# A change to a kernel

A Trainium2 kernel in raw Bass. Each change is traced through the code before it is run; then its result is given, and at the end why.

## The inputs

From the reference program:

~~~python
D_MODEL = 1024
BATCH = 1
SEQ = 256
DEPTH = 1
D_MIX = D_MODEL
N_MIXERS = 4
GROUP_W = D_MIX // N_MIXERS
HEAD_DIM = 64
N_HEADS_GROUP = GROUP_W // HEAD_DIM
QK_SCALE = HEAD_DIM ** -0.5
POOL_WINDOWS = (2, 4, 8, 16)
POOL_CH = GROUP_W // len(POOL_WINDOWS)
MAX_WINDOW = 16
RWKV_DECAY_LORA = 64
RWKV_A_LORA = 64
RWKV_GATE_LORA = 128
RWKV_COLS = 3 * GROUP_W + RWKV_DECAY_LORA + RWKV_A_LORA + RWKV_GATE_LORA
RWKV_GN_EPS = 64e-5
GLA_GATE_LORA = 16
GLA_GATE_TAU = 16.0
GLA_COLS = 4 * GROUP_W + GLA_GATE_LORA
CHUNK = 64
D_IN = GROUP_W + 4 * GROUP_W + RWKV_COLS + GLA_COLS
D_FF = 2816
NORM_EPS = 1e-6
GATE_FLOOR = 1e-30
DEPTH_2 = 2
GRID_W = 64
NA_HEADS = 16
NA_HEAD_DIM = D_MODEL // NA_HEADS
NA_WIN_H = 8
NA_WIN_W = 16
MLA_HEADS = 16
MLA_Q_LORA = D_MODEL // 4
MLA_KV_LORA = D_MODEL // 8
MLA_NOPE = 64
MLA_ROPE = 32
MLA_V = 64
ROPE_THETA = 10000.0
Q_BLOCK = 128
FFN_DIM = 2816
N_EXPERTS = 8
TOP_K = 2
EXPERT_DIM = 1792
_drawn_inputs = setup_inputs
def setup_inputs(seed=0):
    out = dict(first_inputs(seed))
    for name, value in second_inputs(seed + 1).items():
        if name != "x":
            out[name + "_2"] = value
    return out
def setup_inputs(seed=0):
    import zlib
    import numpy as np
    out = dict(_drawn_inputs(seed))
    spreads = {}
    factors = {'pool_b': 6.183,
     'rwkv_k_k': 3.78,
     'rwkv_ln_b': 8.0,
     'na_rpb_2': 4.934,
     'mla_q_norm_2': 8.0,
     'mla_kv_norm_2': 8.0,
     'final_norm_2': 5.563}
    for name, (base, spread) in spreads.items():
        noise = np.random.default_rng([zlib.crc32(name.encode()), seed]).standard_normal(out[name].shape)
        drawn = base * np.exp(spread * noise) if base else spread * noise
        out[name] = __import__('jax').numpy.asarray(drawn.astype(out[name].dtype))
    for name, factor in factors.items():
        out[name] = (out[name] * factor).astype(out[name].dtype)
    return out
~~~

## The kernel

This version passes the check below. Parts that the changes do not touch are left out, as marked.

~~~python
from itertools import zip_longest
from contextlib import ExitStack
import numpy as np
import concourse.bass as bass
from concourse import mybir
F32 = mybir.dt.float32
F32R = mybir.dt.float32r
BF16 = mybir.dt.bfloat16
U32 = mybir.dt.uint32
ALU = mybir.AluOpType
ACT = mybir.ActivationFunctionType
AX_X = mybir.AxisListType.X
P = 128
T = 256
D = 1024
KT = D // P
NB = T // P
# ... lines 18 to 23 left out
G = 256
GT = G // P
HD = 64
# ... lines 27 to 32 left out
ADA_W = 384
ADA_UNITS = 2 * 6 * D // ADA_W
MODS = 6 * KT
AH = 16
GRID = 64
ROWS = T // GRID
WIN_H, WIN_W = 8, 16
QL, ROPE, QH = 256, 32, 96
EPS = 1e-6
GN_EPS = 64e-5
# ... lines 43 to 53 left out
for _name, _n in VECTORS:
    VEC[_name] = sum(VECTORS[i][1] for i in range(len(VEC)))
def shape_constants():
    s, t = np.arange(P)[:, None], np.arange(P)[None, :]
    e = np.arange(EXPERTS)
    main = {"ident": s == t, "ones": np.ones((P, P)),
            "earlier": np.broadcast_to((e[None, :] < e[:, None]).reshape(1, -1), (P, EXPERTS * EXPERTS)),
            "triangle": s <= t, "iota": np.broadcast_to(t + 1.0, (P, P)), "headsum": s // HD == t // HD}
# ... lines 62 to 70 left out
    w = np.array([2, 4, 8, 16])[(np.arange(GT)[None, :] * 2 + np.arange(P)[:, None] // 64)]
    count = np.minimum(np.arange(T)[None, None, :] + 1, w[:, :, None])
    main["invcount"] = (np.float32(1) / count.astype(np.float32)).reshape(P, GT * T)
    main["chunkkeep"] = np.broadcast_to((np.arange(T) % RCHUNK != 0)[None, :], (P, T))
    j, q = np.arange(P)[:, None] % GRID, np.arange(P)[None, :]
    k, first = np.arange(T)[None, :] % GRID, np.clip(j - WIN_W // 2, 0, GRID - WIN_W)
    attn = {"window": np.concatenate([GRID - 1 - q % GRID == j,
                                      np.where((k >= first) & (k < first + WIN_W), 0.0, NEG)], axis=1)}
    n = ROPE // 4
    inv = (np.float32(10000.0) ** (-np.arange(n, dtype=np.float32) / np.float32(n))).astype(np.float32)
# ... lines 81 to 98 stand in the diff
            where[name] = (at, a.shape[1])
            at += a.shape[1]
        return np.ascontiguousarray(np.concatenate([a.astype(np.float32) for a in parts.values()], 1)), where
    return pack(main), pack(attn)
class Lane:
    def __init__(self, sem):
        self.sem, self.n, self.queue, self.seen = sem, 0, [], {}
    def mark(self):
        return (self.sem, self.n)
    def wait(self, *marks):
        for m in marks:
            if m is None:
                continue
            sem, value = m
            if value > 0 and self.seen.get(sem.name, 0) < value:
                self.seen[sem.name] = value
                self.queue.append(lambda e, s=sem, v=value: e.wait_ge(s, v))
    def step(self, make, *after):
        self.wait(*after)
        self.n += 1
        self.queue.append(lambda e: make(e).then_inc(self.sem, 1))
        return self.mark()
# ... lines 121 to 130 left out
def build_program(nc, a, out):
    (_, MAIN), (_, ATT) = shape_constants()
    stack = ExitStack()
    with stack:
        def sb(name, shape, dt=F32, ctx=stack):
            return ctx.enter_context(nc.sbuf_tensor("sb_" + name, shape, dt))
        def sem(name):
            return stack.enter_context(nc.semaphore(name))
        bank = [stack.enter_context(nc.psum_tensor(f"bank{i}", [P, 512], F32)) for i in range(8)]
# ... lines 140 to 151 left out
        rstd = sb("rstd", [P, 2, T])
        sil = sb("sil", [P, 2, T])
        ada_raw = sb("ada_raw", [P, KT, ADA_W])
# ... lines 155 to 163 left out
        spare = ada_raw[:, :, :].rearrange("p k n -> p (k n)")
        late = cst[:, MAIN["headsum"][0]:]
        def C(name, p0=0, p1=P):
            at, n = MAIN[name]
            return cst[p0:p1, at:at + n]
        def V(name, i=0, p0=0, p1=P):
            return vec[p0:p1, VEC[name] + i:VEC[name] + i + 1]
        ident, ones = C("ident"), C("ones")
        def dma(lane, dst, src, name, *after):
            s = sem("in_" + name)
            lane.wait(*after)
            lane.queue.append(lambda e: e.dma_start(dst, src).then_inc(s, 16))
            return (s, 16)
# ... lines 177 to 179 left out
        def meet():
            release()
            for l in (pe, act, dve, pool):
                l.wait(*scratch_free[0])
            return scratch_free[0]
# ... lines 185 to 189 left out
        turn = [0]
# ... lines 191 to 200 left out
        act.wait(*m_eps)
        for l in (pe, dve, pool):
            l.wait(got_main)
# ... lines 204 to 206 left out
        def high(e, s, n):
            e.wait_ge(s_raw[s], 16 * n + 16)
            e.wait_ge(s_used[s], n + 1)
            e.activation(whi[s][:, :], raw[s][:, :], ACT.Copy).then_inc(s_hi[s], 1)
# ... lines 211 to 213 left out
        def fetch(src):
            if split_ahead and src is not None and split_ahead[0][2] is src:
                s, nth, _ = split_ahead.pop(0)
# ... lines 217 to 238 left out
        def square_sum(src, tiles, dst, *after):
            marks = []
            buf = lambda k: (sil if k % 4 < 2 else sq)[:, k % 2, :]
            for k in range(tiles):
                mine = (after[k],) if len(after) == tiles else after
                m = act.step(lambda e, k=k: e.activation(buf(k), src(k), ACT.Square),
                             *mine, marks[k - 4] if k >= 4 else None)
                marks.append(pe.step(lambda e, k=k: e.matmul(dst, ones, buf(k),
                                                             start=k == 0, stop=k == tiles - 1), m))
            return marks[-1]
        def inv_root(dst, src, scale, eps, *after):
            bias = epss[:, 0:1] if eps == EPS else epss[:, 1:2]
            m = act.step(lambda e: e.activation(dst, src, ACT.Sqrt, bias=bias, scale=scale), *after)
            return dve.step(lambda e: e.reciprocal(dst, dst), m)
# ... lines 253 to 264 left out
        s_turned, s_xn, s_high, s_low = (sem("xn_" + n) for n in ("turned", "scaled", "high", "low"))
# ... lines 266 to 274 left out
        def advance(acc, form, row=None, m_row=None, scale_row=None, m_scale=None, end=False):
# ... lines 276 to 282 left out
            def v_add(e, i):
# ... lines 284 to 286 left out
                if form == "half":
                    e.scalar_tensor_tensor(dst, src, 0.5, dst, ALU.mult, ALU.add).then_inc(s_sum, 1)
                elif form == "plain":
                    e.tensor_tensor(dst, src, dst, ALU.add).then_inc(s_sum, 1)
                else:
# ... lines 292 to 296 left out
                    e.tensor_tensor(dst, t, dst, ALU.add).then_inc(s_sum, 1)
            def v_part(e, b):
                e.wait_ge(s_sq, 4 * q0 + 2 * b + 1)
                e.tensor_scalar(part[:, b:b + 1], sums[:, b, 0:1], EPS, None, ALU.add).then_inc(s_part, 1)
# ... lines 301 to 325 left out
            def a_square(e, i):
                b, f = HALVES[i]
                if adds:
                    at = i + 1
                    if scale_row is not None and i == 3:
                        at += 2
                    e.wait_ge(s_sum, s0 + at)
# ... lines 333 to 338 left out
            def a_root(e, b):
                e.wait_ge(s_part, NB * q0 + b + 1)
                e.wait_ge(s_sq, 4 * q0 + 2 * b + 2)
                e.activation(root[:, b:b + 1], sums[:, b, 1:2], ACT.Sqrt, bias=part[:, b:b + 1]).then_inc(s_root, 1)
# ... lines 343 to 351 left out
            at = s0 + adds
# ... lines 353 to 356 left out
        def spread(added, gain, shift, keep, act_at=(), dve_at=()):
# ... lines 358 to 373 left out
            def act_alone(e):
                for i in range(2):
                    e.wait_ge(s_turned, t0 + i + 1)
                    for k in (i, i + 4):
                        e.activation(xn[:, k, :], tile(k), ACT.Identity, scale=gain(k), bias=shift(k)).then_inc(s_half_act, 1)
            def dve_alone(e):
                for i in range(2):
                    e.wait_ge(s_turned, t0 + i + 3)
                    for k in (i + 2, i + 6):
                        e.tensor_scalar(xn[:, k, :], tile(k), gain(k), shift(k), ALU.mult, ALU.add).then_inc(s_half_dve, 1)
# ... lines 384 to 422 left out
        s_ada_raw, s_ada, s_chain, s_adr = sem("ada_landed"), sem("ada_partial"), sem("ada_chain"), sem("ada_summed")
# ... lines 424 to 426 left out
        def ffn(w, n, ada_first, ada_n, parts, following, ada_after=None, weight=None, rolled=False, prelude=None, halved=None,
# ... lines 428 to 455 left out
            def sp_ada(e, j):
                if ada_first + j:
                    e.wait_ge(s_ada, ada_first + j)
                e.dma_start(ada_raw[:, :, :], a["ada"][ada_first + j]).then_inc(s_ada_raw, 16)
            def a_hhi(e, j):
# ... lines 461 to 463 left out
                e.activation(hbuf(j)[0][:, :, :], h[:, :, :], ACT.Copy).then_inc(s_hhi, 1)
# ... lines 465 to 484 left out
            def v_ada(e, j, ks):
# ... lines 486 to 490 left out
                for k in ks:
# ... lines 492 to 497 left out
                    l.then_inc(s_ada if k == KT - 1 else s_chain, 1)
            def p_ada(e, j):
                g = ada_first + j
                e.wait_ge(s_ada, g + 1)
                for i in range(ADA_W // P):
                    at = g * (ADA_W // P) + i
# ... lines 504 to 659 left out
        def linear(chunks, evac, parts, following, between=None):
# ... lines 661 to 682 left out
            got = [fetch(src) for src, _ in chunks[:2]]
            for c, (_, form) in enumerate(chunks):
                s, nth = got[c]
                slots.append(s)
                pe.wait((s_lo[s], nth + 2), marks[c - 3] if c >= 3 else None)
# ... lines 688 to 737 left out
        def fork(flag, m_flag, fits, general):
            lanes = (sp, act, dve, pe, pool)
            for l in lanes:
                l.wait(m_flag)
# ... lines 742 to 764 left out
        def gate_rows(wanted):
# ... lines 766 to 768 left out
            def follow(i):
                n = i // 2
                if i % 2 == 0 and n < len(pieces):
                    layer, part_, dst, f = pieces[n]
                    at = part_ * KT + 4 * f
# ... lines 774 to 781 left out
                if i % 2 == 0 and 0 < n <= len(pieces):
                    _, _, dst, f = pieces[n - 1]
# ... lines 784 to 786 left out
        env = dict(locals())
# ... lines 788 to 797 left out
        turn[0], uses[0] = 1, 1
# ... lines 799 to 801 left out
        def open_high(e, i):
            if i == 0:
                e.wait_ge(s_half[0], 16)
                e.activation(whi[0][:, 0:HALF], raw[0][:, 0:HALF], ACT.Copy).then_inc(s_half[1], 1)
            else:
                e.wait_ge(s_raw[0], 16)
                e.activation(whi[0][:, HALF:], raw[0][:, HALF:], ACT.Copy).then_inc(s_hi[0], 1)
# ... lines 809 to 824 left out
        dve.wait(m_cact)
# ... lines 826 to 828 left out
        for l in (pe, act, dve, pool):
            l.wait(got_cst)
# ... lines 831 to 839 left out
        def take_mod(layer, pieces):
# ... lines 841 to 846 left out
            act.wait(mt)
            dve.wait(mt)
# ... lines 849 to 856 left out
        def keep_row(e, m=m):
            e.wait_ge(*m[-1])
            e.activation(flat_xn[:, 0:D], spare[:, D:2 * D], ACT.Copy).then_inc(s_kept, 1)
# ... lines 860 to 865 left out
        (A_, na, _), (B_, nb, _) = split_ahead
# ... lines 867 to 869 left out
        with ExitStack() as ctx:
            row = spare[:, 2 * D:3 * D]
            R = router(env, ctx, m_row2, m)
            def dense():
                comb, mc = combination(env, R)
                act.wait(R["low"], (R["gathered"][1], 4))
                dve.wait(R["low"])
                parts = split_xn(m)
                for l in (pe, dve):
                    l.wait(mc)
# ... lines 880 to 898 left out
def token_mixer(env, m_in):
    a, sb, bank, pe, act, dve, pool = (env[n] for n in ("a", "sb", "bank", "pe", "act", "dve", "pool"))
    C, V, ident, ones, dma, meet = (env[n] for n in ("C", "V", "ident", "ones", "dma", "meet"))
    linear, square_sum, inv_root, rstd, y = (env[n] for n in ("linear", "square_sum", "inv_root", "rstd", "xn"))
    with ExitStack() as outer:
# ... lines 904 to 926 left out
        spare = env["ada_raw"][:, :, :].rearrange("p k n -> p (k n)")
        two = lambda z: z.rearrange("p (k t) -> p k t", k=GT)
# ... lines 929 to 939 left out
        for l in (pe, act, dve):
            l.wait(m_zero[-1])
        pe.wait(w_lora[3], w_lora[4])
        dve.wait(m_unit)
# ... lines 944 to 976 left out
        def gated_attention(bufs, banks, q, k, g, v_id, dst, gate_scale, m_g, m_q, m_k):
# ... lines 978 to 997 left out
            def decay(n):
                e_, qz = ex[n % 2], qd[n % 2].rearrange("p k t -> p (k t)")
                lo, hi, _ = parts_of(n)
                m3 = AC(e_, e_, ACT.Exp, *apart[n], scale=gate_scale)
                m4 = TT(pool, hi(qz), hi(e_), hi(qf), ALU.mult, m3, m_q(), read.get(n - 2))
                ready[n] = (TT(dve, lo(e_), lo(e_), lo(kf), ALU.mult, m3, m_k()), m4)
            def pairs(n):
# ... lines 1005 to 1007 left out
                for ti in range(GT):
                    for blk in range(NB if w < P else 1):
                        tb = blk if w < P else 1
# ... lines 1011 to 1017 left out
            def collect(n):
                w = levels[n]
                for hh in range(2):
                    src = b_sc[hh][:, :].rearrange("p (i b t) -> p i b t", i=GT, b=NB)
                    if w < P:
                        mask = (C(f"level{w}") if w else ident).bitcast(U32)
                        mask = mask.rearrange("p (i b t) -> p i b t", i=1, b=1).broadcast_to([P, GT, NB, P])
# ... lines 1025 to 1058 left out
        hq, hf, hi_, hg = (p[:, 2 * i:2 * i + 2, :] for i in (1, 2, 3, 4))
# ... lines 1060 to 1084 left out
        def hgrn_tail():
            ms = square_sum(lambda k: hq[:, k, :], GT, bank[4][:, 0:T], own["done"])
            yield
            mr = inv_root(rstd3[:, 0, :], bank[4][:, 0:T], 1.0 / G, EPS, ms)
# ... lines 1089 to 1092 left out
        def gla():
# ... lines 1094 to 1103 left out
            m3 = STT(tmp2, gate2, -1.0, gate2, ALU.mult, ALU.min, m2)
# ... lines 1105 to 1111 left out
        def gla_tail():
            yield
            mr = head_rstd(rstd2, gq, tmp2, 5, 1.0 / HD, EPS, lent["done"])
# ... lines 1115 to 1123 left out
        for _ in zip_longest(*streams):
            pass
        for l in (pe, act, dve, pool):
            l.wait(*held.values(), *w_lora, *w_pool)
# ... lines 1128 to 1131 left out
        with ExitStack() as c3:
# ... lines 1133 to 1159 left out
            for i in range(8):
                m3 = STT(rw[:, i, :], sh[:, i, :], V("rwkv_mu", i), rw[:, i, :], ALU.mult, ALU.add, m1, m2)
# ... lines 1162 to 1193 left out
            dve.wait(lent["end"])
# ... lines 1195 to 1230 left out
            spare = env["ada_raw"][:, :, :].rearrange("p k n -> p (k n)").rearrange("p (i n t) -> p i n t", n=4, t=P)
# ... lines 1232 to 1239 left out
            outs = {}
            def bc(z, n):
                return z.rearrange("p (n t) -> p n t", n=1).broadcast_to([P, n, P])
            def tile_stages(ti):
# ... lines 1244 to 1251 left out
                for blk in range(NB):
# ... lines 1253 to 1256 left out
                    for hh in range(2):
                        m3 = MM(bc_[:, hh * P:(hh + 1) * P], qr[:, ti, 0, hh, ts], bp[:, ti, ts], True, True, free[2])
# ... lines 1259 to 1279 left out
                mr = act.step(lambda e: e.activation(yy[:, :, HD:P], zs, ACT.Copy), mz, m_it)
# ... lines 1281 to 1301 left out
                for n, (hh, blk) in enumerate(probs):
                    ts = slice(blk * P, (blk + 1) * P)
                    mq_ = MM(bb_[hs(hh), ts], yy[:, n, 0:HD], arbt[:, n, :], True, True, my)
# ... lines 1305 to 1309 left out
                for c in (0, 2, 1):
                    if c == 1:
                        pe.wait(m2)
# ... lines 1313 to 1354 left out
            mr = head_rstd(rstd[:, :, :], oo[:, :, :], tmp[:, :, :], 6, 1.0 / HD, GN_EPS, m1)
            for i in range(GT):
                m1 = STT(oo[:, i, :], oo[:, i, :], V("rwkv_ln_w", i), rstd[:, i, :], ALU.mult, ALU.mult, mr)
                m1 = STT(oo[:, i, :], oo[:, i, :], V("rwkv_ln_b", i), r[:, i, :], ALU.add, ALU.add, m1)
                m_rwkv = TT(dve, r[:, i, :], oo[:, i, :], y[:, 4 + i, :], ALU.mult, m1)
            meet()
        env["sp"].wait(m_gat, m_win)
        for j, t0 in enumerate((0, 2, 10, 18)):
# ... lines 1363 to 1367 left out
    step, n = ap.ap[-1]
    return bass.AP(tensor=ap.tensor, offset=ap.offset + step * (n - 1), ap=[*ap.ap[:-1], [-step, n]])
def attend(env, ctx, tag, scores, values, scale, bias, m_ready, follow, mask=None, order=None):
    sb, bank, pe, act, dve, pool = (env[n] for n in ("sb", "bank", "pe", "act", "dve", "pool"))
    ident, y = env["ident"], env["xn"]
    s = [env["h"], env["sil"], sb(f"s2_{tag}", [P, NB, T], ctx=ctx)]
    pt = [env["rstd"], sb(f"pt_{tag}", [P, NB, T], ctx=ctx)]
    mx = sb(f"mx_{tag}", [P, AH, 4], ctx=ctx)
    m_exp, m_nrm, m_pv, m_tr, m_out = {}, {}, {}, {}, {}
    m_sread, m_tread = {}, {}
    def softmax(i):
        sb_, bk = s[i % 3], bank[i % 2]
# ... lines 1380 to 1388 stand in the diff
                    sb_[:, q, :], bk[:, q * T:(q + 1) * T], bias[:, q, i, :], 1.0, -3e38, ALU.add, ALU.max,
                    mx[:, i, q:q + 1]), m, m_tr.get(i - 3))
            src = sb_[:, :, :]
        else:
            src = bk[:, :].rearrange("p (q t) -> p q t", q=NB)
            m1 = dve.step(lambda e: e.reduce_max(mx[:, i, 0:2], src, AX_X), m)
        m1 = dve.step(lambda e: e.tensor_scalar(mx[:, i, 0:2], mx[:, i, 0:2], -scale, None, ALU.mult), m1)
        m_sread[i] = m1
        for q in range(NB):
            m_exp[i] = act.step(lambda e, q=q: e.activation(sb_[:, q, :], src[:, q, :], ACT.Exp, bias=mx[:, i, q:q + 1],
                                                            scale=scale, accum_out=mx[:, i, 2 + q:3 + q]),
                                m1, m_tr.get(i - 3))
        if bias is None:
            m_sread[i] = m_exp[i]
    def normalised(i):
        m3 = dve.step(lambda e: e.reciprocal(mx[:, i, 2:4], mx[:, i, 2:4]), m_exp[i])
        for q in range(NB):
            m3 = pool.step(lambda e, q=q: e.tensor_scalar(s[i % 3][:, q, :], s[i % 3][:, q, :], mx[:, i, 2 + q:3 + q],
                                                          None, ALU.mult), m3)
        m_nrm[i] = m3
    def transposed(i):
        bk = bank[2 + i % 2]
        for kb in range(NB):
            for q in range(NB):
                m = pe.step(lambda e, kb=kb, q=q: e.transpose(bk[:, kb * T + q * P:kb * T + (q + 1) * P],
# ... lines 1414 to 1418 left out
    def weigh(i):
        hp, bk = i % 2 * HD, bank[4 + i // 2 % 2]
        for kb in range(NB):
# ... lines 1422 to 1440 left out
def neighbourhood(env, early, m_in):
    a, sb, bank, act, dve, pool = (env[n] for n in ("a", "sb", "bank", "act", "dve", "pool"))
    dma, meet, linear = (env[n] for n in ("dma", "meet", "linear"))
    assert ROWS <= WIN_H
    (_, _), (_, att) = shape_constants()
    with ExitStack() as ctx:
# ... lines 1447 to 1450 left out
        bias = sb("na_bias", [P, NB, AH, ROWS, GRID], ctx=ctx)
        win = sb("na_win", [P, P + T], ctx=ctx)
        mask = sb("na_mask", [P, P + T], BF16, ctx=ctx)
        got_bias = env["sem"]("in_bias")
        def load_bias(e, j):
# ... lines 1456 to 1458 left out
            if j % 2 and j < 8:
                q4 = j // 2
                e.dma_start(bias[:, q4 // 2, q4 % 2 * 8:q4 % 2 * 8 + 8, :, :],
                            a["na_bias"][:, q4 // 2, q4 % 2 * 8:q4 % 2 * 8 + 8, :, :]).then_inc(got_bias, 16)
        early["bias"] = load_bias
        at = att["window"][0]
        got_win = dma(pool, win[:, :], a["att"][:, at:at + P + T], "window", *marks)
        m_mask = pool.step(lambda e: e.tensor_copy(mask[:, :], win[:, :]), got_win)
        m_b = (got_bias, 64)
# ... lines 1468 to 1474 left out
        def evac_v(c, b, m):
            dst = v[:, :, c * CW:(c + 1) * CW]
            return act.step(lambda e: e.activation(dst, b[:, :].rearrange("p (b n) -> p b n", b=NB), ACT.Copy), m)
        ch = env["chunks"]
        m1 = linear([(w, "channels") for w in ch["na_qk"]] + [(w, "tokens") for w in ch["na_v"]],
                    lambda c, b, m: evac_qk(c, b, m) if c < 8 else evac_v(c - 8, b, m), m_in, ch["na_o"][:2])
        meet()
        def scores(i, qb):
            hp = i % 2 * HD
            return q[hp:hp + HD, i // 2, qb * P:(qb + 1) * P], k[hp:hp + HD, i // 2, :]
# ... lines 1485 to 1491 stand in the diff
    return env["project"](ch["na_o"], m, env["first"]["ffn3"]), kept[3]
def latent(env, m_in):
    a, sb, bank, pe, act, dve, pool = (env[n] for n in ("a", "sb", "bank", "pe", "act", "dve", "pool"))
    dma, meet, linear, V, y = (env[n] for n in ("dma", "meet", "linear", "V", "xn"))
    square_sum, inv_root, rstd = (env[n] for n in ("square_sum", "inv_root", "rstd"))
# ... lines 1497 to 1598 stand in the diff
def router(env, ctx, m_row, parts):
    a, sb, sem, bank, pe, act, dve, pool = (env[n] for n in ("a", "sb", "sem", "bank", "pe", "act", "dve", "pool"))
    dma, C, ident, ones, xn, xhi, xlo = (env[n] for n in ("dma", "C", "ident", "ones", "xn", "xhi", "xlo"))
    E = EXPERTS
    marks = env["scratch_free"][0]
    wr = sb("wr", [P, KT, E], ctx=ctx)
    pr = sb("pr", [P, NB, E], ctx=ctx)
    st = sb("rst", [P, NB], ctx=ctx)
    gt = sb("rgt", [P, NB, E, E], ctx=ctx)
    eq = sb("req", [P, NB, E, E], ctx=ctx)
# ... lines 1609 to 1619 left out
    plain = [env[n][:, :, :].rearrange("p k t -> p (k t)") for n in ("h", "sil", "sq", "rstd")]
    (r_logit, r_turned, r_taken, r_pos, r_total, r_exp, r_high, r_plain, r_low, r_scr, r_less, r_rank, r_pick, r_flag,
     r_ghi, r_glo) = (sem("router_" + n) for n in (
        "logits", "turned", "taken", "positions", "totals", "exp", "high", "plain", "low", "tables", "less", "ranks",
        "picks", "flag", "gathered_high", "gathered_low"))
    got = dma(pool, wr[:, :, :], a["router"], "router", *marks)
    def pe_route(e):
        e.wait_ge(*got)
# ... lines 1628 to 1637 left out
        before = C("triangle")
# ... lines 1639 to 1645 left out
        e.matmul(TOTAL, ones, tk[:, 1, :], start=False, stop=True).then_inc(r_total, 1)
# ... lines 1647 to 1663 left out
    def act_route(e):
# ... lines 1665 to 1667 left out
        for i, (b, q) in enumerate(TURNS):
            e.wait_ge(r_turned, i + 1)
            e.activation(xt[0][:, b, q * 512:(q + 1) * 512], bank[i][:, :], ACT.Copy).then_inc(r_high, 1)
            e.activation(plain[i], bank[i][:, :], ACT.Copy).then_inc(r_plain, 1)
# ... lines 1672 to 1684 left out
    m2 = TT(eq[:, :, :, :], other, own, ALU.is_equal, m)
    m = dve.step(lambda e: e.reduce_max(st[:, :], src, AX_X))
    dve.wait(m)
    dve.plain(lambda e: e.tensor_tensor(pr[:, :, :], src, wide(st), ALU.subtract).then_inc(r_less, 1))
    m1 = TT(gt[:, :, :, :], other, own, ALU.is_gt)
    m2 = TT(eq[:, :, :, :], eq[:, :, :, :], first, ALU.mult, m2)
    m = TT(gt[:, :, :, :], gt[:, :, :, :], eq[:, :, :, :], ALU.add, m1, m2)
    m = dve.step(lambda e: e.reduce_sum(eq[:, :, 0, :], gt[:, :, :, :], AX_X), m)
    dve.wait(m)
# ... lines 1694 to 1708 left out
    dve.wait((r_high, 1))
    dve.plain(lambda e: v_low(e, 0))
    m2 = TT(pos[:, :, :], POS.rearrange("p (b e) -> p b e", b=NB), tk[:, :, :], ALU.mult, (r_pos, 1))
    dve.wait(m2)
    dve.plain(lambda e: picks(e, (0, 1)))
    m1 = dve.step(lambda e: e.reduce_max(full[:, 0:1], TOTAL, AX_X), (r_total, 1))
    m1 = dve.step(lambda e: e.tensor_scalar(full[:, 1:2], full[:, 0:1], float(SLOTS), None, ALU.is_gt), m1)
    dve.wait(m1)
    dve.plain(lambda e: e.tensor_copy(flag[:, :], full[0:1, 1:2]).then_inc(r_flag, 1))
    for i in range(1, 4):
        dve.wait((r_high, i + 1))
# ... lines 1720 to 1723 left out
def combination(env, R):
    bank, pe, dve, ident = (env[n] for n in ("bank", "pe", "dve", "ident"))
    comb = env["late"][:, 0:EXPERTS * T].rearrange("p (e t) -> p e t", e=EXPERTS)
    for i in range(EXPERTS):
        bk = bank[6 + i // 2 % 2]
# ... lines 1729 to 1737 left out
def dispatched(env, ctx, R, row, m_row):
    a, sb, bank, pe, act, dve, sp = (env[n] for n in ("a", "sb", "bank", "pe", "act", "dve", "sp"))
    sem, ident, x, xn, spare = (env[n] for n in ("sem", "ident", "x", "xn", "spare"))
# ... lines 1741 to 1745 left out
    (A_, na, _), (B_, nb, _) = env["split_ahead"]
# ... lines 1747 to 1753 left out
    keys = sb("keys", [P, T], F32R, ctx=ctx)
# ... lines 1755 to 1769 left out
    n_silu, n_mult, n_ht, n_hhi, n_hlo = (sem("moe_" + n) for n in ("silu", "mult", "turned", "high", "low"))
# ... lines 1771 to 1788 left out
    def high(e, c):
        if c < LAST:
# ... lines 1791 to 1795 left out
            e.activation(highs[c % 4][:, :], ring[(c - 2) % NR], ACT.Copy).then_inc(m_hi, 1)
# ... lines 1797 to 1881 left out
    def a_keys(e, ex):
# ... lines 1883 to 1886 left out
        e.activation(share[:, :], KEYS[:, T:T + 1], ACT.Copy).then_inc(n_keys, 1)
# ... lines 1888 to 1905 left out
    def a_hhi(e, j):
# ... lines 1907 to 1909 left out
        e.activation(hhi2[:, j % 2, :], HT[:, 0:2 * P], ACT.Copy).then_inc(n_hhi, 1)
# ... lines 1911 to 1920 left out
    def a_slots(e, pp, r):
        e.wait_ge(n_gath, 4 * (pp - 1) + r + 1)
        for part, count in ((0, n_xhi), (1, n_xlo)):
            src = bank[5 + part][:, :].rearrange("p (k e t) -> p e k t", k=2, e=2)
            at = 2 * pp % 3
            if at < 2:
                e.activation(xg[part][:, at:at + 2, 2 * r:2 * r + 2, :], src, ACT.Copy).then_inc(count, 1)
            else:
                e.activation(xg[part][:, 2, 2 * r:2 * r + 2, :], src[:, 0], ACT.Copy)
                e.activation(xg[part][:, 0, 2 * r:2 * r + 2, :], src[:, 1], ACT.Copy).then_inc(count, 1)
# ... lines 1931 to 1944 left out
    def a_yhi(e, ex):
        for f in range(2):
# ... lines 1947 to 1949 left out
            e.activation(yhi[:, f * 512:(f + 1) * 512], y32[f], ACT.Copy).then_inc(n_yhi, 1)
# ... lines 1951 to 1955 left out
    def v_add(e, ex, pieces):
        for i in pieces:
# ... lines 1958 to 1960 left out
            e.tensor_tensor(xs, SC(ex, i)[:, :], xs, ALU.add).then_inc(n_add, 1)
# ... lines 1962 to 1965 left out
    def sp_moe(e):
# ... lines 1967 to 1972 left out
        e.dma_start(spare[:, 0:D], bass.AP(tensor=fr.tensor, offset=fr.offset, ap=[[0, P], [1, D]])).then_inc(s_final, 16)
    def act_moe(e):
        for r in range(4):
            dst, src = first_slots(r, 0)
            e.wait_ge(r_ghi, r + 1)
            e.activation(dst, src, ACT.Copy).then_inc(n_xhi, 1)
# ... lines 1979 to 2054 left out
    sp.wait(*env["scratch_free"][0], R["high"], R["plain"])
    act.wait(R["tables"])
    dve.wait(m_row)
    pe.wait(R["low"])
    sp.plain(sp_moe)
    act.plain(act_moe)
    dve.plain(dve_moe)
    pe.plain(pe_moe)
    return [(n_add, 4 * (EXPERTS - 1) + i + 1) for i in range(4)], spare[:, 0:D], (s_final, 16)
def column_chunks(w):
    return w.reshape(KT, P, -1, CW).transpose(2, 1, 0, 3).reshape(-1, P, CHUNK)
def row_chunks(w):
    return w.reshape(-1, 2, P, D).transpose(0, 2, 1, 3).reshape(-1, P, CHUNK)
# ... lines 2068 to 2073 stand in the diff
    rows = np.arange(ROWS)
    qrow = 2 * np.arange(NB)[None, :] + q[:, None] // GRID
    qcol = GRID - 1 - q % GRID
    dr = WIN_H - 1 + rows[None, None, :] - qrow[:, :, None]
    dc = GRID - 1 + k[None, :] - qcol[:, None]
    got = wide[:, dr[:, :, :, None], dc[:, None, None, :]]
    return got.transpose(1, 2, 0, 3, 4)
def layout(inp):
    g = {k: np.asarray(v) for k, v in inp.items()}
    (main, _), (att, _) = shape_constants()
    tiles = lambda w: w.reshape(-1, P, w.shape[-1]).transpose(1, 0, 2)
    vec = np.concatenate([g[n].reshape(-1, P).T for n, _ in VECTORS], axis=1)
    w_in = g["w_in"][0]
    qkv = g["na_w_qkv_2"][0]
    ada = g["w_ada_2"].reshape(2, KT, P, 6 * D // ADA_W, ADA_W).transpose(0, 3, 2, 1, 4)
    moe_in, moe_out = g["moe_w_gu_2"][0], g["moe_w_down_2"][0]
    return {
        "x": tiles(g["x"][0]), "vec": vec, "rows": np.stack([g["norm_final"], g["final_norm_2"]]), "cst": main, "att": att,
        "ffn1": ffn_chunks(g["ffn1_w_in"][0], g["ffn1_w_out"][0]),
        "ffn2": ffn_chunks(g["ffn2_w_in"][0], g["ffn2_w_out"][0]),
        "ffn3": ffn_chunks(g["ffn_w_gu_2"][0], g["ffn_w_down_2"][0]),
        "moe": np.concatenate([ffn_chunks(moe_in[e], moe_out[e]) for e in range(EXPERTS)]),
        "ada": ada.reshape(ADA_UNITS, P, KT, ADA_W),
        "w_in": column_chunks(w_in[:, :MIX_TILES * P]), "w_in_ga": tiles(w_in[:, MIX_TILES * P:]),
        "w_out": row_chunks(g["w_out"][0]),
        "rwkv_w2": g["rwkv_w2"][0], "rwkv_a2": g["rwkv_a2"][0], "rwkv_g2": g["rwkv_g2"][0],
        "gla_w2": g["gla_w2"][0], "pool_w": g["pool_w"][0],
# ... lines 2101 to 2107 stand in the diff
def kernel(**inputs):
    import concourse.bacc as bacc
    from concourse.bass_utils import run_bass_kernel_spmd
    nc = bacc.Bacc("TRN2", target_bir_lowering=False, num_devices=1)
    arrays = {"in_" + k: np.ascontiguousarray(v) for k, v in layout(inputs).items()}
    aps = {k[3:]: nc.dram_tensor(k, v.shape, mybir.dt.from_np(v.dtype), kind="ExternalInput").ap()
           for k, v in arrays.items()}
    out = nc.dram_tensor("out", (P, NB, D), F32, kind="ExternalOutput").ap()
    build_program(nc, aps, out)
    r = run_bass_kernel_spmd(nc, [arrays], core_ids=[0])
    got = r.results[0]["out"]
    return np.ascontiguousarray(got.transpose(1, 0, 2).reshape(1, T, D))
~~~

## The check

Each version is built for the chip and then run in the instruction-level simulator with its race detector on. The run must end, and the outputs must be finite and agree with the reference within bounds. A version can fail by a data race, a semaphore race, a deadlock, NaN or inf, wrong values, a read of memory that it has not written, or a refusal by the build. The simulator fills memory that was never written with NaN and refuses most reads of bytes that still belong to an earlier tile.

## Change 1, to the kernel above

~~~diff
--- before.py
+++ after.py
@@ -81,18 +81,19 @@
     pos = np.arange(T)
     ang = np.concatenate([(pos // GRID).astype(np.float32)[:, None] * inv,
                           (pos % GRID).astype(np.float32)[:, None] * inv], axis=-1).astype(np.float32)
-    cos, sin = np.ones((P, T)), np.zeros((P, T))
-    cos[HD:QH] = np.repeat(np.cos(ang), 2, axis=1).T
-    sin[HD:QH] = np.repeat(np.sin(ang), 2, axis=1).T
-    turn = np.zeros((P, P))
-    for i in range(ROPE // 2):
-        a, b = HD + 2 * i, HD + 2 * i + 1
-        turn[b, a], turn[a, b] = -1.0, 1.0
+    cos, sin, both = (np.ones((P, T)) for _ in range(3))
+    swap = np.arange(ROPE) ^ 1
+    sign = np.where(np.arange(ROPE) % 2 == 0, -1.0, 1.0)
+    for at in (HD, QH):
+        cos[at:at + ROPE] = np.repeat(np.cos(ang), 2, axis=1).T
+        sin[at:at + ROPE] = np.repeat(np.sin(ang), 2, axis=1).T
+    both[HD:QH], both[QH:] = cos[HD:QH], sign[:, None] * sin[QH:]
     place, placeturn = np.zeros((P, P)), np.zeros((P, P))
     for i in range(ROPE):
-        place[i, HD + i] = 1.0
-        placeturn[i] = turn[HD + i]
-    attn |= {"cos": cos, "sin": sin, "turn": turn, "place": place, "placeturn": placeturn}
+        for at in (HD, QH):
+            place[i, at + i] = 1.0
+            placeturn[swap[i], at + i] = sign[i]
+    attn |= {"turned": both, "cos": cos, "sin": sin, "place": place, "placeturn": placeturn}
     def pack(parts):
         at, where = 0, {}
         for name, a in parts.items():
@@ -1380,9 +1381,9 @@
         for q in range(NB):
             if mask is not None:
                 pe.step(lambda e, q=q: e.matmul(bk[:, q * T:(q + 1) * T], *mask(i), start=True, stop=False),
-                        *m_ready, m_sread.get(i - 2))
+                        *m_ready(i), m_sread.get(i - 2))
             m = pe.step(lambda e, q=q: e.matmul(bk[:, q * T:(q + 1) * T], *scores(i, q), start=mask is None, stop=True),
-                        *m_ready, m_sread.get(i - 2))
+                        *m_ready(i), m_sread.get(i - 2))
         if bias is not None:
             for q in range(NB):
                 m1 = dve.step(lambda e, q=q: e.tensor_tensor_reduce(
@@ -1485,7 +1486,7 @@
         spare = env["spare"]
         follow, kept = env["gate_rows"]([(0, 2, spare[:, 0:D]), (0, 5, spare[:, D:2 * D])])
         m = attend(env, ctx, "na", scores, lambda i, kb: v[:, kb, i * HD:(i + 1) * HD], 1.0,
-                   bias[:, :, :, :, :].rearrange("p b h r c -> p b h (r c)"), [*m1, m_b, m_mask], follow, lambda i: (mask[i % 2 * HD:i % 2 * HD + HD, 0:P], mask[i % 2 * HD:i % 2 * HD + HD, P:P + T]),
+                   bias[:, :, :, :, :].rearrange("p b h r c -> p b h (r c)"), lambda i: [*m1, m_b, m_mask], follow, lambda i: (mask[i % 2 * HD:i % 2 * HD + HD, 0:P], mask[i % 2 * HD:i % 2 * HD + HD, P:P + T]),
                    lambda z: backwards(z.rearrange("p (r c) -> p r c", c=GRID)))
         m = env["split_xn"](m)
         env["release"]()
@@ -1497,102 +1498,95 @@
     (_, _), (_, att) = shape_constants()
     with ExitStack() as ctx:
         marks = env["scratch_free"][0]
+        spare = env["spare"]
         lat = sb("lat", [P, 3, T], ctx=ctx)
-        kr = sb("kr", [P, T], ctx=ctx)
-        tab = sb("tab", [P, sum(n for _, n in att.values())], ctx=ctx)
-        wukv = sb("wukv", [P, AH * 2 * HD], ctx=ctx)
+        kr = rstd[:, 0, :]
         v = sb("mla_v", [P, NB, D], ctx=ctx)
-        wuq = env["ada_raw"][:, :, :].rearrange("p k n -> p (k n)").rearrange("p (k n) -> p k n", k=2)
-        def A(name, n=None, p0=0, p1=P):
+        wuq = sb("wuq", [P, 2, AH * P], ctx=ctx)
+        wukv, tab, tab0 = spare[:, 0:2 * D], spare[:, 2 * D:3 * D], att["turned"][0]
+        def A(name, p0=0, p1=P):
             at, w = att[name]
-            return tab[p0:p1, at:at + (n or w)]
-        rp = slice(HD, QH)
+            return tab[p0:p1, at - tab0:at - tab0 + w]
+        rp = slice(HD, P)
         with ExitStack() as c1:
             wd = sb("wd", [P, KT, QL + P + ROPE], ctx=c1)
             gd = dma(pool, wd[:, :, :], a["mla_down"], "down", *marks)
-            got = [dma(pool, tab[:, :], a["att"], "tab"), dma(pool, wukv[:, :], a["mla_ukv"], "ukv"),
-                   dma(pool, wuq, a["mla_uq"], "uq", (env["s_ada"], ADA_UNITS), m_in[-1])]
-            outs = [(bank[4][:, 0:T], 0, P), (bank[4][:, T:2 * T], P, P), (bank[5][:, 0:T], 2 * P, P),
-                    (bank[6][0:ROPE, 0:T], 3 * P, ROPE)]
-            for o, at, n in outs:
+            got_q = dma(pool, wuq[:, :, :], a["mla_uq"], "uq")
+            got_tab = dma(pool, tab, a["att"][:, tab0:tab0 + D], "tab", (env["s_ada"], ADA_UNITS))
+            got_kv = dma(pool, wukv, a["mla_ukv"], "ukv")
+            def down(o, at, n):
                 for n_, k_ in enumerate((0, 4, 2, 6, 1, 5, 3, 7)):
-                    m = pe.step(lambda e, o=o, at=at, n=n, k_=k_, n_=n_: e.matmul(
+                    m = pe.step(lambda e, n_=n_, k_=k_: e.matmul(
                         o, wd[:, k_, at:at + n], y[:, k_, :], start=n_ == 0, stop=n_ == KT - 1), gd, m_in[k_])
-            m1 = act.step(lambda e: e.activation(lat[:, 0:2, :], bank[4][:, :].rearrange("p (k t) -> p k t", k=2),
-                                                 ACT.Copy), m)
-            m2 = act.step(lambda e: e.activation(lat[:, 2, :], bank[5][:, 0:T], ACT.Copy), m)
-            m3 = dve.step(lambda e: e.tensor_copy(kr[0:ROPE, :], bank[6][0:ROPE, 0:T]), m)
-            meet()
-        for l in (pe, dve, act, pool):
-            l.wait(*got)
-        ms = square_sum(lambda k_: lat[:, k_, :], 2, bank[3][:, 0:T], m1)
-        mr = inv_root(rstd[:, 0, :], bank[3][:, 0:T], 1.0 / QL, EPS, ms)
+                return m
+            down(bank[4][:, 0:T], 0, P)
+            m_q = down(bank[4][:, T:2 * T], P, P)
+            m_kv = down(bank[5][:, 0:T], 2 * P, P)
+            ms_q = square_sum(lambda k_: bank[4][:, k_ * T:(k_ + 1) * T], 2, bank[3][:, 0:T], m_q)
+            m_kr = down(bank[6][0:ROPE, 0:T], 3 * P, ROPE)
+        mr = inv_root(rstd[:, 0, :], bank[3][:, 0:T], 1.0 / QL, EPS, ms_q)
         for i in range(2):
-            m_cq = dve.step(lambda e, i=i: e.scalar_tensor_tensor(lat[:, i, :], lat[:, i, :], V("mla_q_norm_2", i),
-                                                                  rstd[:, 0, :], ALU.mult, ALU.mult), mr)
-        ms = square_sum(lambda k_: lat[:, 2, :], 1, bank[3][:, T:2 * T], m2, mr)
-        mr = inv_root(rstd[:, 1, :], bank[3][:, T:2 * T], 1.0 / P, EPS, ms)
-        m_ckv = dve.step(lambda e: e.scalar_tensor_tensor(lat[:, 2, :], lat[:, 2, :], V("mla_kv_norm_2"),
+            m_cq = dve.step(lambda e, i=i: e.scalar_tensor_tensor(lat[:, i, :], bank[4][:, i * T:(i + 1) * T],
+                                                                  V("mla_q_norm_2", i), rstd[:, 0, :],
+                                                                  ALU.mult, ALU.mult), mr)
+        ms = square_sum(lambda k_: bank[5][:, 0:T], 1, bank[7][:, 0:T], m_kv, ms_q)
+        m_krc = dve.step(lambda e: e.tensor_copy(kr[0:ROPE, :], bank[6][0:ROPE, 0:T]), m_kr, m_cq)
+        mr = inv_root(rstd[:, 1, :], bank[7][:, 0:T], 1.0 / P, EPS, ms)
+        m_ckv = dve.step(lambda e: e.scalar_tensor_tensor(lat[:, 2, :], bank[5][:, 0:T], V("mla_kv_norm_2"),
                                                           rstd[:, 1, :], ALU.mult, ALU.mult), mr)
         q = sb("mla_q", [P, AH, T], ctx=ctx)
         k = sb("mla_k", [P, AH, T], ctx=ctx)
-        m_pad = [pool.step(lambda e, z=z: e.memset(z[QH:P, :, :], 0.0)) for z in (q, k)]
-        pe.step(lambda e: e.matmul(bank[2][0:QH, 0:T], A("place", QH, 0, ROPE), kr[0:ROPE, :], start=True, stop=True), m3)
-        m = pe.step(lambda e: e.matmul(bank[2][0:QH, T:2 * T], A("placeturn", QH, 0, ROPE), kr[0:ROPE, :],
-                                       start=True, stop=True))
-        m1 = dve.step(lambda e: e.tensor_tensor(kr[rp, :], bank[2][rp, 0:T], A("cos", None, HD, QH), ALU.mult), m)
-        m2 = dve.step(lambda e: e.tensor_tensor(k[rp, 0, :], bank[2][rp, T:2 * T], A("sin", None, HD, QH), ALU.mult), m)
-        m1 = dve.step(lambda e: e.tensor_tensor(kr[rp, :], kr[rp, :], k[rp, 0, :], ALU.add), m1, m2)
-        m_krot = m1
-        vcols = wukv[:, :].rearrange("p (h n) -> p h n", n=2 * HD)
-        prev = []
-        for b in range(NB):
-            for hf in range(2):
-                bk = bank[4 + hf]
-                m = pe.step(lambda e, b=b, hf=hf, bk=bk: e.matmul(
-                    bk[:, :], lat[:, 2, b * P:(b + 1) * P], vcols[:, 8 * hf:8 * hf + 8, HD:2 * HD],
-                    start=True, stop=True), m_ckv, *prev)
-                m_v = act.step(lambda e, b=b, hf=hf, bk=bk: e.activation(v[:, b, hf * 512:(hf + 1) * 512], bk[:, :],
-                                                                         ACT.Copy), m)
-                if hf:
-                    prev = [m_v]
-        mk_, mq_, mt_ = {}, {}, {}
-        for l in (pe, act, dve):
-            l.wait(m_v, m_krot, m_ckv, m_cq)
-        pe.wait(*m_pad)
-        for i in range(AH // 2):
-            kb, qb, tb = bank[0 + i % 2], bank[2 + i % 2], bank[4 + i % 2]
-            for j in range(2):
-                hh = 2 * i + j
-                m = pe.step(lambda e, hh=hh, j=j, kb=kb: e.matmul(
-                    kb[0:HD, j * T:(j + 1) * T], vcols[:, hh, 0:HD], lat[:, 2, :], start=True, stop=True), mk_.get(i - 2))
-            mk_[i] = act.step(lambda e, i=i, kb=kb: e.activation(
-                k[0:HD, 2 * i:2 * i + 2, :], kb[0:HD, :].rearrange("p (h t) -> p h t", h=2), ACT.Copy), m)
+        for l in (act, dve, pool):
+            l.wait(m_kr)
+        m = None
+        for i, name in enumerate(("place", "placeturn")):
+            m = pe.step(lambda e, i=i, name=name: e.matmul(bank[6][:, i * T:(i + 1) * T], A(name, 0, ROPE), kr[0:ROPE, :],
+                                                           start=True, stop=True), got_tab, m_krc)
+        m1 = dve.step(lambda e: e.tensor_tensor(kr[rp, :], bank[6][rp, 0:T], A("cos", HD), ALU.mult), m, got_tab)
+        m2 = dve.step(lambda e: e.tensor_tensor(k[rp, 0, :], bank[6][rp, T:2 * T], A("sin", HD), ALU.mult), m)
+        m_krot = dve.step(lambda e: e.tensor_tensor(kr[rp, :], kr[rp, :], k[rp, 0, :], ALU.add), m1, m2)
+        vcols = wukv.rearrange("p (h n) -> p h n", n=2 * HD)
+        m_krs, m_qs, m_ks = {}, {}, {}
+        def queries(i):
+            qb = bank[2 + i % 2]
             for j in range(2):
                 hh = 2 * i + j
                 for kt in range(2):
-                    m = pe.step(lambda e, hh=hh, j=j, kt=kt, qb=qb: e.matmul(
-                        qb[0:QH, j * T:(j + 1) * T], wuq[:, kt, hh * QH:(hh + 1) * QH], lat[:, kt, :],
-                        start=kt == 0, stop=kt == 1), m_cq, mq_.get(i - 2))
-            qs = q[:, 2 * i:2 * i + 2, :]
-            mq_[i] = act.step(lambda e, qs=qs, qb=qb: e.activation(
-                qs[0:QH], qb[0:QH, :].rearrange("p (h t) -> p h t", h=2), ACT.Copy), m)
-            m = pe.step(lambda e, qs=qs, tb=tb: e.matmul(tb[0:QH, :], A("turn", QH), qs,
-                                                         start=True, stop=True), mq_[i], mt_.get(i - 2))
-            two = lambda z: z.rearrange("p (n t) -> p n t", n=1).broadcast_to([ROPE, 2, T])
-            m_kr = pool.step(lambda e, i=i: e.tensor_copy(k[rp, 2 * i:2 * i + 2, :],
-                                                          kr[rp, :].rearrange("p (n t) -> p n t", n=1)
-                                                          .broadcast_to([ROPE, 2, T])), m_krot)
-            m1 = pool.step(lambda e, qs=qs: e.tensor_tensor(qs[rp], qs[rp], two(A("cos", None, HD, QH)), ALU.mult), m)
-            m2 = dve.step(lambda e, tb=tb, i=i: e.tensor_tensor(
-                env["h"][rp, :, :], tb[rp, :].rearrange("p (h t) -> p h t", h=2), two(A("sin", None, HD, QH)),
-                ALU.mult), m, mt_.get(i - 1))
-            mt_[i] = dve.step(lambda e, qs=qs: e.tensor_tensor(qs[rp], qs[rp], env["h"][rp, :, :], ALU.add), m1, m2)
-        meet()
-        spare = env["spare"]
+                    m = pe.step(lambda e, hh=hh, j=j, kt=kt: e.matmul(
+                        qb[:, j * T:(j + 1) * T], wuq[:, kt, hh * P:(hh + 1) * P], lat[:, kt, :],
+                        start=kt == 0, stop=kt == 1), got_q, m_cq, m_qs.get(i - 2))
+            m_qs[i] = dve.step(lambda e: e.tensor_tensor(
+                q[:, 2 * i:2 * i + 2, :], qb[:, :].rearrange("p (h t) -> p h t", h=2),
+                A("turned").rearrange("p (n t) -> p n t", n=1).broadcast_to([P, 2, T]), ALU.mult), m)
+        def keys(i):
+            kb = bank[i % 2]
+            for j in range(2):
+                m = pe.step(lambda e, j=j: e.matmul(kb[0:HD, j * T:(j + 1) * T], vcols[:, 2 * i + j, 0:HD], lat[:, 2, :],
+                                                    start=True, stop=True), m_ckv, m_ks.get(i - 2))
+            m_ks[i] = act.step(lambda e: e.activation(
+                k[0:HD, 2 * i:2 * i + 2, :], kb[0:HD, :].rearrange("p (h t) -> p h t", h=2), ACT.Copy), m)
+            m_krs[i] = pool.step(lambda e: e.tensor_copy(
+                k[rp, 2 * i:2 * i + 2, :], kr[rp, :].rearrange("p (n t) -> p n t", n=1).broadcast_to([HD, 2, T])), m_krot)
+        queries(0)
+        queries(1)
+        for b in range(NB):
+            for hf in range(2):
+                bk = bank[4 + 2 * b + hf]
+                m = pe.step(lambda e, b=b, hf=hf, bk=bk: e.matmul(
+                    bk[:, :], lat[:, 2, b * P:(b + 1) * P], vcols[:, 8 * hf:8 * hf + 8, HD:2 * HD],
+                    start=True, stop=True), got_kv, m_ckv, m_krot)
+                m_v = act.step(lambda e, b=b, hf=hf, bk=bk: e.activation(v[:, b, hf * 512:(hf + 1) * 512], bk[:, :],
+                                                                         ACT.Copy), m)
+        for i in range(AH // 2):
+            keys(i)
+            if i + 2 < AH // 2:
+                queries(i + 2)
+        dve.wait(m_krs[AH // 2 - 1])
+        pool.wait(m_krs[AH // 2 - 1])
         follow, kept = env["gate_rows"]([(1, 2, spare[:, 0:D]), (1, 5, spare[:, 2 * D:3 * D])])
         m = attend(env, ctx, "mla", lambda i, qb: (q[:, i, qb * P:(qb + 1) * P], k[:, i, :]),
-                   lambda i, kb: v[:, kb, i * HD:(i + 1) * HD], float(QH) ** -0.5, None, [m_kr, m_v], follow)
+                   lambda i, kb: v[:, kb, i * HD:(i + 1) * HD], float(QH) ** -0.5, None,
+                   lambda i: [m_ks[i // 2], m_qs[i // 2], m_krs[i // 2], m_v], follow)
         m = env["split_xn"](m)
         env["release"]()
     return env["project"](env["chunks"]["mla_o"], m, env["first"]["moe"]), kept[1], kept[3]
@@ -2068,6 +2062,9 @@
 def ffn_chunks(w_in, w_out):
     f = w_out.shape[0]
     return np.stack([column_chunks(w_in[:, :f]), column_chunks(w_in[:, f:]), row_chunks(w_out)], axis=1)
+def turned_columns(w):
+    w = w.reshape(QL, AH, QH)
+    return np.concatenate([w, w[:, :, HD + (np.arange(ROPE) ^ 1)]], axis=2).reshape(QL, AH * P)
 def bias_tiles(rpb):
     wide = np.pad(rpb, ((0, 0), (0, 0), (GRID - WIN_W, GRID - WIN_W)))
     q, k = np.arange(P), np.arange(GRID)
@@ -2101,7 +2098,7 @@
         "na_qk": column_chunks(qkv[:, :2 * D]), "na_v": column_chunks(qkv[:, 2 * D:]),
         "na_o": row_chunks(g["na_w_o_2"][0]),
         "na_bias": bias_tiles(g["na_rpb_2"][0]),
-        "mla_down": tiles(g["mla_w_down_2"][0]), "mla_uq": tiles(g["mla_w_uq_2"][0]),
+        "mla_down": tiles(g["mla_w_down_2"][0]), "mla_uq": tiles(turned_columns(g["mla_w_uq_2"][0])),
         "mla_ukv": g["mla_w_ukv_2"][0], "mla_o": row_chunks(g["mla_w_o_2"][0]),
         "router": tiles(g["moe_w_router_2"][0]),
     }
~~~

### Trace

1. Hunks in the diff's order.
 - Constants: `turn` goes, `turned` arrives; `cos` and `sin` now cover rows 64..95 and 96..127, and `place` and `placeturn` cover columns 64..95 and 96..127.
 - `attend`: `*m_ready` becomes `*m_ready(i)` for the score matmuls into `bank[i % 2]`.
 - `neighbourhood`: passes a lambda that returns its old list.
 - `latent`: `kr` moves to `rstd[:, 0, :]`, `wukv` and `tab` to `spare`, `wuq` to its own tensor. Both `meet()` calls go. Banks 0 to 7 are dealt out anew, and the per-pair marks `m_ks`, `m_qs`, `m_krs` are new.
 - Layout: `turned_columns` gives 128 columns per head.

2. Constants. `sign[i]` is -1 for even i. The q rows 64..95 become q·cos, and rows 96..127 become the swapped q times sign·sin. `place` puts kr at both 64+i and 96+i, and `placeturn[swap[i], at + i] = sign[i]` gives sign_i·kr[i^1] at both. The rotated k therefore stands twice, and the dot product is (q cos + sign q_swap sin)·k_rot, the same rotation as before. The width from `turned` is 256·3 + 128·2 = 1024 = D, matching `a["att"][:, tab0:tab0 + D]`. `window` keeps its own offset. `turned_columns` gives 64 + 32 + 32 = 128 columns, agreeing with `hh * P:(hh + 1) * P`. The numbers hold.

3. Space and tenancy. `spare` has KT·ADA_W = 3072 columns = 3D; `wukv` takes 0:2048 and `tab` 2048:3072, with no overlap. The new `wuq` is 16 KiB, while the old `kr`, `tab` and `wukv` (about 14 KiB) leave, so growth is about 2 KiB. `q` reuses `wd`'s bytes without `meet()`: `for l in (act, dve, pool): l.wait(m_kr)` waits for the last matmul that reads `wd`, and matmuls complete in order as the Trainium skill's TensorE page states. That closes.

4. DMAs into `spare`. `got_tab` waits for `(env["s_ada"], ADA_UNITS)`, and `got_kv` follows it on the same lane, so it is issued after that wait too. The old mark `m_in[-1]` is gone. Does an earlier reader of `spare` remain? `keep_row` copies `spare[:, D:2 * D]` out, and the increment of `s_ada` comes from `v_ada` at its last k. Whether `advance` keeps a temporary in `spare` lies in lines left out, so nothing is concluded there.

5. Down projections. Banks 4, 5 and 6 receive the outputs. The squares read bank 4 after `m_q`, which covers both halves. The second `square_sum` writes `sil[:, 0, :]` again only after `ms_q`, when PE has read it. `kr` shares `rstd[:, 0, :]` with the q norm: `m_krc` waits for `m_cq`, whose two DVE steps are the last readers. Every DVE product has one PSUM input. The `rp` slice is 64:128. These are legal and ordered.

6. Reuse of the banks in the middle. `queries(1)` writes bank 3, which ACT's square root read; `m_cq` lies behind that through `mr`. The v matmuls write bank 4 (read by `m_cq`), bank 5 (read by `m_ckv`), bank 6 (read up to `m_krot`) and bank 7 (read by the square root before `m_ckv`). Their waits `got_kv, m_ckv, m_krot` cover all four. Within the pair loop:
 - i=0: `keys(0)` into bank 0, `queries(2)` into bank 2 after `m_qs[0]`.
 - i=3: `keys(3)` into bank 1 after `m_ks[1]`, `queries(5)` into bank 3 after `m_qs[3]`.
 - i=6: `keys(6)` into bank 0 after `m_ks[4]`.
 - i=7: `keys(7)` into bank 1 after `m_ks[5]`; no queries follow.
 Inside the loop each reuse waits on the previous reader.

7. The change of hands to `attend`. Formerly `meet()` stood between the loop and `attend`, making PE wait for every lane. It is removed; only `dve.wait` and `pool.wait` on `m_krs[7]` stand there now. Who still reads banks 0 and 1? `m_ks[6]` is the ACT copy `kb[0:HD, :]` from bank 0, and `m_ks[7]` is the one from bank 1. `softmax(0)` opens with `bk = bank[i % 2]`, bank 0, and PE issues `e.matmul(bk[:, q * T:(q + 1) * T], *scores(i, q), ...)` after `*m_ready(0), m_sread.get(-2)`. The latter is None. The former is `m_ks[0], m_qs[0], m_krs[0], m_v`.

8. Do those marks imply `m_ks[6]`? Counting ACT steps from the first v copy as 1: v copies 1..4, `m_ks[0]` 5, `m_ks[5]` 10, `m_ks[6]` 11, `m_ks[7]` 12. `m_ready(0)` asks for at most 5. The largest ACT value PE has waited for is 10, by `keys(7)`. The DVE mark `m_qs[0]` and the POOL mark `m_krs[0]` are older and do not depend on ACT step 11. The latest DVE wait, `queries(7)` on `m_qs[5]`, does not reach ACT step 11 either. Nothing printed orders PE's first score matmul after the ACT read of bank 0.

9. Is it a real overlap? `keys(6)` ends, ACT starts copying 512 columns from bank 0, PE runs only the two matmuls of `keys(7)` and then writes bank 0 columns 0:256 on all partitions. The copy reads partitions 0..63 of the same bank. The PSUM page of the Trainium skill says that a TensorE write and a ScalarE read of one bank and quadrant are not arbitrated, and must be guarded by semaphore. `softmax(1)` repeats this on bank 1: `m_ready(1)` still names `m_ks[0]`, while ACT step 12 may be reading bank 1.

10. Could an earlier wait on PE in `attend` cover it? The lines from `def attend` to the score matmul are printed and, with no mask passed by `latent`, hold no other PE wait. `gate_rows` setup and the driving loop are partly left out; nothing printed there waits for `m_ks[6]`.

11. Remaining places. Banks 2 and 3 are next written by transposes, which follow `m_nrm`, which follows DVE steps later than `m_qs[7]`. `pt` reuses `rstd`, holding `kr`: DVE waits for `m_krs[7]`, and ACT's first exponent follows DVE's maximum, so either engine writes after it. Rows written by `follow` over `wukv` stand behind the key matmuls if produced through a later PE step; the copying lines are left out.

12. Weighing: arithmetic, shapes and space hold. The missing order between the last two key copies and the first two score heads in banks 0 and 1 exists on every schedule that the printed waits allow, and comes before any output. The race detector should report it first, as an access to a PSUM bank that nothing orders. The residual doubt is a hidden PE wait in the unprinted loop or in `gate_rows`.

Verdict before the run: it fails with a data race (chance of passing: 14 in 100).

### Result

The version failed with a data race.

~~~text
PsumBankConflict: PSUM bank conflict (core 0): Activation READ(bank0) and the earlier PE WRITE(bank0) both use PSUM bank 0, partitions 0-31, and nothing orders them: the earlier instruction is PE instruction #6221 and engine Activation is only synchronized with PE instructions through #6217.
Prior Instruction I-13219 :  PE Matmult out=[dt.float32@bank0_set+256:[[512, 128], [1, 256]]] in=[dt.float32@sb_mla_k_set:[[4096, 128], [1, 256]], dt.float32@sb_mla_q_set+128:[[4096, 128], [1, 128]]] start_tensor_calc=True stop_tensor_calc=True tile_size=(128, 128) tile_position=(0, 0)  update:S[done_pe]++1
Current Instruction I-1981 : ACT Activation wait:S[done_pe]>=673 out=[dt.float32@sb_mla_k_set+3072:[[4096, 64], [1, 512]]] in=[dt.float32@bank0_set:[[512, 64], [1, 512]], 0, 1, 0] func=ActivationFunctionType.Copy  update:S[done_act]++1
~~~

## Trying a fix

Steps 7 to 9 found this. PE #6221 is `softmax(0)`'s score matmul for q=1 (`bank0_set+256`); the Activation reading bank 0 into `sb_mla_k_set+3072` is `m_ks[6]`, head 12, synchronized only through #6217. Waiting for `m_ks[7]` on PE covers both copies, hence banks 0 and 1.

~~~diff
--- before.py
+++ after.py
@@ -1582,4 +1582,5 @@
             if i + 2 < AH // 2:
                 queries(i + 2)
+        pe.wait(m_ks[AH // 2 - 1])
         dve.wait(m_krs[AH // 2 - 1])
         pool.wait(m_krs[AH // 2 - 1])
~~~

ACT counts its copies in order, so the new PE wait on `m_ks[7]` also covers `m_ks[6]` before either score bank is written. No space or increment is added, and the copy needs only earlier key matmuls, so no cycle arises. Banks 2 and 3 follow later DVE steps. The residual risk is a later hazard behind this fault, chiefly in the left-out `follow` lines or the uses of `spare`. Chance of passing: 83 in 100.

The patched version passed the check.

The pass confirms that PE waiting for `m_ks[7]` cures the fault; the patched version was not run on a chip. Bank 1 was mended in the same line, but no run tested it alone. The wait orders a little more than bank 0 needs: it gives up the overlap of head 0's scores with the last copy, from bank 1. The lambda handed to `attend` could name the last reader of each bank instead. The pass shows no fault in the left-out `follow` lines or in the uses of `spare`.

## Why change 1 failed

The rule is on the PSUM page of the Trainium skill: a TensorE write and a ScalarE read of one bank and quadrant at once are not arbitrated and raise an error. In the passing kernel the turn matmul made PE wait for `mq_[i]`, an ACT step issued after `mk_[i]`, and `meet()` stood before `attend`. Both went. The result on a chip could be wrong if they overlap, or if the score lands before the copy reads (not run).

The trace in hindsight. The forecast before the first run was right, and steps 7 to 9 decided it. Steps 4, 10 and 11 rested in part on left-out lines; the message closes step 10's doubt for bank 0, since no hidden wait covers `m_ks[6]`. The message does not reach the same gap at bank 1 in `softmax(1)`; the patched version closes it too, because PE waits for `m_ks[7]` before head 0.

To carry over. When a barrier between two phases is replaced by per-item marks, check that the first write to each reused PSUM bank is ordered, by its own wait or through earlier ones, after the last access of every other engine to the parts of that bank it touches, as well as after the writes of the data the new instruction reads.
